# A change to a kernel

A Trainium2 kernel in raw Bass. Each change is traced through the code before it is run; then its result is given, and at the end why.

## The inputs

From the reference program:

~~~python
D_MODEL = 1024
BATCH = 1
SEQ = 2048
DEPTH = 2
CHUNK = 64
N_A_LAYERS = DEPTH // 2
N_B_LAYERS = DEPTH - N_A_LAYERS
RET_HEADS = 4
RET_QK_DIM = D_MODEL // RET_HEADS
RET_V_DIM = 2 * RET_QK_DIM
RET_WIDTH = RET_HEADS * RET_V_DIM
SWA_HEADS = 16
SWA_KV_HEADS = 2
SWA_GROUP = SWA_HEADS // SWA_KV_HEADS
SWA_HEAD_DIM = 64
SWA_WIDTH = SWA_HEADS * SWA_HEAD_DIM
WINDOW = 128
WINDOW_CHUNKS = WINDOW // CHUNK
ROPE_THETA = 10000.0
EPS = 1e-6
NEG_INF = -1e30
kernel_name = "yoco_retention_swa_sink_hybrid"
_drawn_inputs = setup_inputs
def setup_inputs(seed: int = 0) -> dict:
    key = jax.random.key(seed)
    ks = jax.random.split(key, 12)
    f32 = jnp.float32
    x = jax.random.normal(ks[0], (BATCH, SEQ, D_MODEL), f32)
    ret_norm = 1.0 + 0.02 * jax.random.normal(ks[1], (N_A_LAYERS, D_MODEL), f32)
    ret_w_in = jax.random.normal(ks[2], (N_A_LAYERS, D_MODEL, 2 * D_MODEL + 2 * RET_WIDTH), f32) * D_MODEL ** -0.5
    ret_w_out = jax.random.normal(ks[3], (N_A_LAYERS, RET_WIDTH, D_MODEL), f32) * RET_WIDTH ** -0.5
    kv_norm = 1.0 + 0.02 * jax.random.normal(ks[4], (D_MODEL,), f32)
    w_kv = jax.random.normal(ks[5], (D_MODEL, 2 * SWA_KV_HEADS * SWA_HEAD_DIM), f32) * D_MODEL ** -0.5
    swa_norm = 1.0 + 0.02 * jax.random.normal(ks[6], (N_B_LAYERS, D_MODEL), f32)
    swa_w_in = jax.random.normal(ks[7], (N_B_LAYERS, D_MODEL, 2 * SWA_WIDTH), f32) * D_MODEL ** -0.5
    swa_sinks = 2.0 + jax.random.normal(ks[8], (N_B_LAYERS, SWA_HEADS), f32)
    swa_w_out = jax.random.normal(ks[9], (N_B_LAYERS, SWA_WIDTH, D_MODEL), f32) * SWA_WIDTH ** -0.5
    final_norm = 1.0 + 0.02 * jax.random.normal(ks[10], (D_MODEL,), f32)
    return {"x": x, "ret_norm": ret_norm, "ret_w_in": ret_w_in, "ret_w_out": ret_w_out,
            "kv_norm": kv_norm, "w_kv": w_kv, "swa_norm": swa_norm, "swa_w_in": swa_w_in,
            "swa_sinks": swa_sinks, "swa_w_out": swa_w_out, "final_norm": final_norm}
def setup_inputs(seed=0):
    import zlib
    import numpy as np
    out = dict(_drawn_inputs(seed))
    spreads = {}
    factors = {'kv_norm': 8.0, 'swa_norm': 8.0, 'swa_sinks': 8.0, 'final_norm': 2.923}
    for name, (base, spread) in spreads.items():
        noise = np.random.default_rng([zlib.crc32(name.encode()), seed]).standard_normal(out[name].shape)
        drawn = base * np.exp(spread * noise) if base else spread * noise
        out[name] = __import__('jax').numpy.asarray(drawn.astype(out[name].dtype))
    for name, factor in factors.items():
        out[name] = (out[name] * factor).astype(out[name].dtype)
    return out
~~~

## The kernel

This version passes the check below. Parts that the changes do not touch are left out, as marked.

~~~python
from contextlib import ExitStack
import numpy as np
import concourse.bass as bass
from concourse import mybir
F32 = mybir.dt.float32
F32R = mybir.dt.float32r
I32 = mybir.dt.int32
ALU = mybir.AluOpType
ACT = mybir.ActivationFunctionType
AX_X = mybir.AxisListType.X
P = 128
SEQ, D = 2048, 1024
BT = 512
BLOCKS = SEQ // BT
TT = BT // P
KT = D // P
HEADS, DK, DV = 4, 256, 512
RC = 256
SH, SKV, SD = 16, 2, 64
CH = 64
NCH = BT // CH
EPS = 1e-6
X_ORDER = (4, 5, 6, 7, 0, 1, 2, 3)
NEG = -1e30
CHUNK = 2048
HEAD_CHUNKS = 8
POST_CHUNKS = 14
KV, Q0, Q1, O0 = 0, 1, 5, 10
GATE_CHUNK = [3, 3, 4, 4, 7, 7, 8, 9]
HALF_CHUNKS = (8, 9)
STEP_CHUNK = {0: 6, 3: 7, 7: 8, 10: 9, 12: 10, 15: 11}
BLOCK_CHUNKS = HEADS * HEAD_CHUNKS + POST_CHUNKS
class Count:
    def __init__(self, sem, head=0, post=0, unit=1, credit=0):
        self.sem, self.head, self.post = sem, head, post
        self.unit, self.credit = unit, credit
        self.total = HEADS * head + post
class Place:
    def __init__(self, section, b=0, h=None):
        self.section, self.b, self.h = section, b, h
    def __call__(self, c, n):
        if self.section == "start":
            return n * c.unit
        base = c.credit + n
        if self.section == "post":
            base += HEADS * c.head
        assert base > 0
        value = self.b * (c.total * c.unit) + base * c.unit
        if self.section == "head" and c.head:
            value = value + self.h * (c.head * c.unit)
        return value
def build(nc, x, x_t, stream, rope_a, rope_b, mask, ident, ret_cols, gains, sinks, fnorm, out):
    with ExitStack() as ctx:
        def sb(name, shape, dt=F32):
            return ctx.enter_context(nc.sbuf_tensor(name, shape, dt))
        def count(name, **kw):
            return Count(ctx.enter_context(nc.semaphore(name)), **kw)
        ps = ctx.enter_context(nc.psum_tensor("ps", [P, 8, 512], F32))
# ... lines 59 to 62 left out
        split_w = nc.dram_tensor("split_w", [BLOCK_CHUNKS * P, 2, CHUNK], F32, kind="Internal").ap()
# ... lines 64 to 67 left out
        kwin = sb("kwin", [P, SKV, 10, CH])
# ... lines 69 to 77 left out
        nprev = sb("nprev", [P, 1])
# ... lines 79 to 94 left out
        mx = sb("mx", [P, 4])
        mxs = sb("mxs", [P, 4])
        nm = sb("nm", [P, 2, 4])
# ... lines 98 to 120 left out
        qt = ff[:, 0:4096].rearrange("p (i n f c) -> p i n f c", i=2, n=NCH, f=4)
        sgt = ff[:, 4096:8192].rearrange("p (f t) -> p f t", f=KT)
        probs = ff[:, 8192:9216].rearrange("p (a j k) -> p a j k", a=2, j=4)
# ... lines 124 to 222 left out
        qk_masked = count("qk_masked", post=2)
        mx_done = count("row_max", post=16)
# ... lines 225 to 227 left out
        e_done = count("exps", post=16)
# ... lines 229 to 244 left out
        INITS, CONSTS = 6, 4
        passed = ctx.enter_context(nc.semaphore("waits_passed"))
        block = ctx.enter_context(nc.Block())
        def chunk_view(c, kt):
            return [w[c % 2].rearrange("p (k n) -> p k n", k=kt) for w in (whi, wlo)]
        def chunk_gain(n):
            c = n - HEADS * HEAD_CHUNKS
            if c < 0 or c >= O0:
                return None
            if c == KV:
                return 1, 0, KT, CHUNK
            if c in (Q0, Q0 + 1, Q1, Q1 + 1):
                return 2, 4 * ((c - Q0) % 2), 4, CHUNK
            return 2, 0, KT, CHUNK // 2 if c in HALF_CHUNKS else CHUNK
        @block.sync
        def _(sp):
            sp.dma_start(gain[:, :, :], gains).then_inc(gain_loaded.sem, 16)
            def width(n):
                return CHUNK // 2 if n - HEADS * HEAD_CHUNKS in HALF_CHUNKS else CHUNK
            def raw_source(n):
                post = n - HEADS * HEAD_CHUNKS
                row = n - (post > HALF_CHUNKS[0])
                first = CHUNK // 2 if post == HALF_CHUNKS[1] else 0
                return stream[row * P:(row + 1) * P, first:first + width(n)]
            def store_chunk(n):
                sp.wait_ge(w_ready[n % 2].sem, 16 * (n // 2 + 1))
                sp.dma_start(split_w[n * P:(n + 1) * P, :, 0:width(n)],
                             whl[n % 2][:, :, 0:width(n)].bitcast(F32)).then_inc(w_stored[n % 2].sem, 16)
            for n in range(BLOCK_CHUNKS):
# ... lines 274 to 276 left out
                if n == 0:
                    for dst, src in ((idt[:, :], ident), (rcol[:, :], ret_cols), (tri[:, :], mask), (sink[:, :, :], sinks)):
                        sp.dma_start(dst, src).then_inc(consts.sem, 16)
                if n >= 1:
                    store_chunk(n - 1)
            store_chunk(BLOCK_CHUNKS - 1)
            for i in range(2):
                sp.wait_ge(w_stored[i].sem, 16 * (BLOCK_CHUNKS // 2))
            def load_split(at, c, src, width):
                sp.wait_ge(w_used.sem, at(w_used, c - 1))
                sp.dma_start(whl[c % 2][:, :, 0:width].bitcast(F32), src).then_inc(w_ready[c % 2].sem, 16)
            with sp.Fori(1, BLOCKS) as b:
                with sp.Fori(0, HEADS) as h:
# ... lines 290 to 297 left out
        def _(pool):
# ... lines 299 to 302 left out
            pool.memset(ones[:, :], 1.0).then_inc(inits.sem, 1)
            pool.memset(nprev[:, :], NEG).then_inc(inits.sem, 1)
            pool.wait_ge(mhalf_set.sem, 1)
            pool.wait_ge(gain_loaded.sem, 16)
            def x_root(n):
                cols = slice(4, 16) if n else slice(0, 4)
                pool.wait_ge(xms_done.sem, n + 1)
                pool.tensor_tensor(xall[:, cols], xms[:, cols], mhalf[:, cols], ALU.pow).then_inc(xrstd_done.sem, 1)
            def h_root(at, n):
                pool.wait_ge(ms_done.sem, at(ms_done, n))
                pool.tensor_tensor(rstd[:, :], ms[:, :], mhalf[:, 0:4], ALU.pow).then_inc(rstd_done.sem, 1)
# ... lines 314 to 328 left out
            def o_root(at):
                pool.wait_ge(o_var.sem, at(o_var, 1))
                pool.tensor_tensor(ors[:, :], ov2[:, :], mhalf[:, 0:4], ALU.pow).then_inc(o_rstd.sem, 1)
# ... lines 332 to 359 left out
        def _(pe):
            def three(dst, lhs, rhs, start, stop):
                pe.matmul(dst, lhs[0], rhs[0], start=start, stop=False)
                pe.matmul(dst, lhs[0], rhs[1], start=False, stop=False)
                return pe.matmul(dst, lhs[1], rhs[0], start=False, stop=stop)
            def over_tokens(t, bank, c, width, xs, first_kt, kts, start, stop):
                w = chunk_view(c, kts)
                for k in range(kts):
                    tok = slice(t * P, (t + 1) * P)
                    mm = three(ps[:, bank, 0:width], [v[:, first_kt + k, tok] for v in xs],
                               [v[:, k, 0:width] for v in w], start and k == 0, stop and k == kts - 1)
                return mm
            xs = [xhi, xlo]
            def w_wait(at, c):
                pe.wait_ge(w_ready[c % 2].sem, at(w_ready[c % 2], c // 2 + 1))
            def next_rms_row(at, bank):
                pe.wait_ge(xdiag_done.sem, at(xdiag_done, 1))
                for t in range(TT):
                    mm = pe.matmul(ps[:, bank, t * P:(t + 1) * P], rdiag[:, t, :], idt[:, :], start=True, stop=True)
                mm.then_inc(xrow_mm.sem, 1)
            def one_block(b, first, last):
# ... lines 381 to 428 left out
                    def update(c, times=1):
                        for d in range(2):
                            for k in range(2):
                                t = 2 * c + k
                                mm = three(ps[:, 2 * c + d, :], [v[:, t, d * P:(d + 1) * P] for v in kthl],
                                           [v[:, t, :] for v in vhl], k == 0, k == 1)
                            if first and c == 0 and d == 0:
                                mm.then_inc(o_cross.sem, 1)
                        mm.then_inc(u_mm.sem, times)
                    def cross(t):
                        for d in range(2):
                            mm = three(ps[:, 4 + t, :], [v[:, d, t * P:(t + 1) * P] for v in qhl],
                                       [v[:, d, :] for v in rhl], d == 0, False)
                        return mm
                    def inner(t, alone=False):
                        c = t // 2
                        for k in range(t % 2 + 1):
                            mm = three(ps[:, 4 + t, :], [v[:, c, k, (t % 2) * P:(t % 2 + 1) * P] for v in shl],
                                       [v[:, 2 * c + k, :] for v in vhl], alone and k == 0, k == t % 2)
                        mm.then_inc(o_mm.sem, 1)
# ... lines 449 to 465 left out
                    def transpose_y(t):
                        pe.wait_ge(y_done.sem, at(y_done, t + 1))
                        for e in range(4):
                            tr = pe.transpose(ps[:, 4 + t, e * P:(e + 1) * P], on[:, t, e * P:(e + 1) * P], idt[:, :])
                        tr.then_inc(yt_mm.sem, 1)
# ... lines 471 to 493 left out
                if first:
                    one_head(0, True)
                with pe.Fori(1 if first else 0, HEADS) as h:
                    one_head(h)
# ... lines 498 to 507 left out
                for k in range(KT):
                    if k in (0, 4, 5, 6, 7):
                        pe.wait_ge(x_lo.sem, at(x_lo, max(k + 1, 4)))
                    for t in range(TT):
                        mm = three(ps[:, t, 0:256], [v[:, k, t * P:(t + 1) * P] for v in xs],
# ... lines 513 to 515 left out
                def query_tile(i, half, t):
                    mm = over_tokens(t, (4 if i == 0 else 0) + t, Q0 + half, BT, xs, 4 * half, 4, half == 0, half == 1)
                    if half == 1 and t < 3:
                        mm.then_inc(q2_mm.sem, 1)
                    elif t == 3:
                        mm.then_inc(w_used.sem, 1)
                def transpose_q(i, t):
                    pe.wait_ge(q2_rot.sem, at(q2_rot, 2 * (4 * i + t + 1)))
                    for f in range(4):
                        tr = pe.transpose(ps[:, (4 if i == 0 else 0) + t, f * P:(f + 1) * P],
                                          qrot[:, f * P:(f + 1) * P], idt[:, :])
                    tr.then_inc(q2_tr.sem, 1)
# ... lines 528 to 536 left out
                for t in range(TT):
                    mm = pe.matmul(ps[:, 1, t * P:(t + 1) * P], rdiag[:, t, :], idt[:, :], start=True, stop=True)
                mm.then_inc(rrow_mm.sem, 1)
                w_wait(at, Q0 + 2 - 1)
# ... lines 541 to 547 left out
                def gate_half(f, half):
                    c = GATE_CHUNK[f]
                    if half == 0 and GATE_CHUNK[f - 1] != c:
                        w_wait(at, c)
                    width = CHUNK // 2 if c in HALF_CHUNKS else CHUNK
                    w = [v[c % 2][:, 0:width].rearrange("p (k n) -> p k n", k=KT) for v in (whi, wlo)]
                    col = 0 if c in HALF_CHUNKS else (f % 2) * P
                    for k in range(4 * half, 4 * half + 4):
                        mm = three(ps[:, f % 4, :], [v[:, k, col:col + P] for v in w],
                                   [v[:, k, :] for v in xs], k == 0, k == KT - 1)
                    if half == 1:
                        mm.then_inc(g2_mm.sem if f in (0, 2, 4) else w_used.sem, 1)
                for f in range(4):
                    if f == 0:
                        pe.wait_ge(k_win.sem, at(k_win, 4))
                    if f == 1:
                        pe.wait_ge(rrow_done.sem, at(rrow_done, 1))
                    gate_half(f, 0)
                    gate_half(f, 1)
                    if f == 0:
                        transpose_q(0, 3)
                def scores(s):
                    i, n = divmod(s, NCH)
                    if n == 0:
                        pe.wait_ge(q2_out.sem, at(q2_out, 4 * (i + 1)))
                    if s >= 2:
                        pe.wait_ge(e_done.sem, at(e_done, s - 1))
                    step = 6 if n % 2 else 5
                    for r in range(2):
                        mm = pe.matmul(ps[:, 4 + s % 2, r * 256:(r + 1) * 256],
                                       qt[:, i, n, 2 * r:2 * r + 2, :].rearrange("p f c -> p (f c)"),
                                       kwin[:, :, n // 2:n // 2 + step + 1:step, :], start=True, stop=True)
                    mm.then_inc(qk.sem, 1)
                def transpose_p(s):
                    pe.wait_ge(p_done.sem, at(p_done, s + 1))
                    if s >= 1:
                        pe.wait_ge(pt_lo.sem, at(pt_lo, s))
                    for j in range(4):
                        tr = pe.transpose(ps[:, 6, j * P:(j + 1) * P], probs[:, s % 2, j, :], idt[:, :])
                    tr.then_inc(p_tr.sem, 1)
                def values(s):
                    n = s % NCH
                    pe.wait_ge(pt_lo.sem, at(pt_lo, s + 1))
                    if s >= 1:
                        pe.wait_ge(y2.sem, at(y2, 2 * s))
                    if s == 0:
                        pe.wait_ge(v_win.sem, at(v_win, 2))
                    three(ps[:, 7, :], [vwin[:, w, n % 2, n // 2, :] for w in range(2)],
                          [v[:, s % 2, :] for v in pthl], True, True).then_inc(pv.sem, 1)
                def window_out(n, half, t):
                    w = chunk_view(2 * half + n, 4)
                    for k in range(4):
                        mm = three(ps[:, 4 * n + t, :], [v[:, 4 * half + k, t * P:(t + 1) * P] for v in y2hl],
                                   [v[:, k, :] for v in w], half == 0 and k == 0, half == 1 and k == 3)
                    if t == 3:
                        mm.then_inc(w_used.sem, 1)
                    elif half == 1:
                        mm.then_inc(o2_mm.sem, 1)
                def filler(s):
                    if s == 0:
                        w_wait(at, Q1)
                    if s < 2:
                        pe.wait_ge(g2_scaled.sem, at(g2_scaled, 2 * s + 2))
                        query_tile(1, 0, 2 * s)
                        query_tile(1, 0, 2 * s + 1)
                    elif s < 6:
                        if s == 2:
                            w_wait(at, Q1 + 2 - 1)
                        query_tile(1, 1, s - 2)
                    elif s < 14:
                        f, half = divmod(s - 6 + 8, 2)
                        if half == 0:
                            pe.wait_ge(q2_out.sem, at(q2_out, f + 1))
                        gate_half(f, half)
                    else:
                        if s == 14:
                            w_wait(at, O0)
                            pe.wait_ge(y2_lo.sem, at(y2_lo, 4))
                        pe.wait_ge(g2_scaled.sem, at(g2_scaled, s - 14 + 5))
                        window_out(0, 0, s - 14)
                for s in range(16 + 2):
                    if s < 16:
                        scores(s)
                    if 4 <= s < 8:
                        transpose_q(1, s - 4)
                    if s >= 16:
                        filler(s)
                    if s >= 2:
                        values(s - 2)
                    if 1 <= s < 17:
                        transpose_p(s - 1)
                    if s < 16:
                        filler(s)
                w_wait(at, O0 + 2 - 1)
                pe.wait_ge(e_done.sem, at(e_done, 16))
                for t in range(TT):
                    if t == 2:
                        pe.wait_ge(pt_lo.sem, at(pt_lo, 16))
                    if t == 3:
                        pe.wait_ge(y2.sem, at(y2, 32))
                    window_out(1, 0, t)
                pe.wait_ge(y2_lo.sem, at(y2_lo, 8))
                for n in range(2):
                    w_wait(at, O0 + 3 + n - 1)
                    for t in range(TT):
                        window_out(n, 1, t)
                        if n == 0 and t == 3 and not last:
                            pe.wait_ge(h2_add.sem, at(h2_add, 1))
                            next_rms_row(at, 0)
            one_block(0, True, False)
            with pe.Fori(1, BLOCKS - 1) as b:
                one_block(b, False, False)
            one_block(BLOCKS - 1, False, True)
        @block.scalar
        def _(act):
            def square_sums(at, final):
                for t in range(TT):
                    if final:
                        act.wait_ge(h2_add.sem, at(h2_add, 5 + t))
                    act.activation(squares[:, t, :], hres[:, t, :], ACT.Square, accum_out=ssq[:, t:t + 1]).then_inc(sq_sum.sem, 1)
            def load_xt(i, blk):
                act.dma_start(xt[:, 4 * i:4 * i + 4, :],
                              x_t[bass.ds(blk * P, P), i * 4 * BT:(i + 1) * 4 * BT].rearrange("p (k t) -> p k t", k=4)
                              ).then_inc(xt_loaded[i].sem, 16)
            def load_ropes(blk):
                act.dma_start(cosa[:, :, :], rope_a[bass.ds(blk * P, P), :].rearrange("p (a t) -> p a t", a=2)).then_inc(ropes_loaded.sem, 16)
                act.dma_start(cosb[:, :, :], rope_b[bass.ds(blk * P, P), :].rearrange("p (a t) -> p a t", a=2)).then_inc(ropes_loaded.sem, 16)
            def load_x(blk):
                act.dma_start(hres[:, :, :], x[bass.ds(blk * BT, BT), :].rearrange("(t p) d -> p t d", p=P)).then_inc(x_loaded.sem, 16)
            def next_hi(at, half):
                act.wait_ge(xt_loaded[half].sem, at(xt_loaded[half], 1))
                for k in range(4 * half, 4 * half + 4):
                    act.activation(xhi[:, k, :], xt[:, k, :], ACT.Copy, scale=gain[:, 0, k:k + 1]).then_inc(x_hi.sem, 1)
            def load_rows(blk):
                act.dma_start(xtok, x[blk * BT:(blk + 1) * BT, :].rearrange("(t p) d -> p t d", p=P)).then_inc(xtok_loaded.sem, 16)
            def row_squares(blk):
                act.wait_ge(xtok_loaded.sem, 16 * blk)
                for t in range(TT):
                    ins = act.activation(xtok[:, t, :], xtok[:, t, :], ACT.Square, accum_out=xssq[:, 4 * blk + t:4 * blk + t + 1])
                ins.then_inc(xsq_sum.sem, 1)
# ... lines 688 to 700 left out
            def store_out(blk):
                for t in range(TT):
                    act.wait_ge(fin.sem, Place("post", blk)(fin, t + 1))
                    act.dma_start(out[bass.ds(blk * BT + t * P, P), :], hres[:, t, :]).then_inc(out_stored.sem, 16)
            def one_block(b, first, last):
                def one_head(h, seam=False):
                    at = Place("head", b, h)
                    col = lambda n: rcol[:, bass.ds(h * 16 + n, 1)]
                    st = state[:, bass.ds(h * (2 * DV), 2 * DV)]
                    act.wait_ge(o_mm.sem, at(o_mm, 0))
# ... lines 711 to 749 left out
                    def yt_to_hi(t):
                        act.wait_ge(yt_mm.sem, at(yt_mm, t + 1))
                        act.activation(ythl[0][:, :, t * P:(t + 1) * P], ps[:, 4 + t, :].rearrange("p (e c) -> p e c", e=4),
                                       ACT.Copy).then_inc(yt_hi.sem, 1)
                    act.wait_ge(o_bias.sem, at(o_bias, 1))
                    for t in range(TT):
                        act.activation(on[:, t, :], ps[:, 4 + t, :], ACT.Identity, scale=oscale[:, t:t + 1],
                                       bias=obias[:, t:t + 1]).then_inc(o_norm.sem, 1)
                    for t in range(TT):
                        if t < 3:
# ... lines 760 to 769 left out
                else:
                    one_head(0, True)
                    with act.Fori(1, HEADS) as h:
                        one_head(h)
# ... lines 774 to 777 left out
                square_sums(at, False)
                act.activation(kwin[:, :, 5, :], kwin[:, :, 9, :], ACT.Copy).then_inc(k_carry.sem, 1)
                act.wait_ge(k_parts.sem, at(k_parts, 2))
                act.wait_ge(v_carry.sem, at(v_carry, 1))
# ... lines 782 to 784 left out
                act.wait_ge(k_carry.sem, at(k_carry, 1))
                for g in range(SKV):
                    rows = slice(g * SD, (g + 1) * SD)
                    for odd in range(2):
                        act.activation(kwin[rows, g, 6 * odd:6 * odd + 4, :],
                                       ps[rows, 0, :].rearrange("p (t o c) -> p t o c", t=TT, o=2)[:, :, odd, :],
                                       ACT.Copy).then_inc(k_win.sem, 1)
                act.wait_ge(rrow_mm.sem, at(rrow_mm, 1))
                act.activation(rrow, ps[:, 1, :], ACT.Copy).then_inc(rrow_done.sem, 1)
                def store_q(i, t):
                    act.wait_ge(q2_tr.sem, at(q2_tr, 4 * i + t + 1))
                    act.activation(qt[:, i, 2 * t:2 * t + 2, :, :],
                                   ps[:, (4 if i == 0 else 0) + t, :].rearrange("p (f n c) -> p n f c", f=4, n=2),
                                   ACT.Copy, scale=SD ** -0.5).then_inc(q2_out.sem, 1)
                def gate_silu(f):
                    act.wait_ge(g2_scaled.sem, at(g2_scaled, f + 1))
                    act.activation(sgt[:, f, :], sgt[:, f, :], ACT.Silu).then_inc(g2_silu.sem, 1)
                for t in range(TT):
                    store_q(0, t)
                for f in range(4):
                    gate_silu(f)
                def split_y(f):
                    act.activation(y2hl[0][:, f, :], sgt[:, f, :], ACT.Copy).then_inc(y2_hi.sem, 1)
                for s in range(18):
                    if s < 16:
                        act.wait_ge(nm_done.sem, at(nm_done, s + 1))
                        if s >= 2:
                            act.wait_ge(p_tr.sem, at(p_tr, s - 1))
                        for j in range(4):
                            act.activation(probs[:, s % 2, j, :], ps[:, 4 + s % 2, j * P:(j + 1) * P], ACT.Exp, bias=nm[:, s % 2, j:j + 1],
                                           accum_out=esum[:, s % 2, j:j + 1])
                        act.wait_ge(sd_done.sem, at(sd_done, s + 1))
                        act.activation(esk[:, s % 2, :], sd[:, s % 2, :], ACT.Exp).then_inc(e_done.sem, 1)
                    if 4 <= s < 8:
                        store_q(1, s - 4)
                    if s >= 1 and s < 17:
                        act.wait_ge(p_tr.sem, at(p_tr, s))
                        if s >= 3:
                            act.wait_ge(pv.sem, at(pv, s - 2))
                        act.activation(pthl[0][:, (s - 1) % 2, :], ps[:, 6, :], ACT.Copy).then_inc(pt_hi.sem, 1)
                    if s == 16:
                        for f in range(4, 8):
                            gate_silu(f)
                    if s in (10, 11):
                        if s == 10:
                            act.wait_ge(y2.sem, at(y2, 16))
                        split_y(2 * (s - 10))
                        split_y(2 * (s - 10) + 1)
                    if s == 16:
                        if not last:
                            act.wait_ge(qk.sem, at(qk, 16))
                            load_xt(1, b + 1)
                            act.wait_ge(g2_scaled.sem, at(g2_scaled, 8))
                            load_ropes(b + 1)
# ... lines 839 to 843 left out
                if not last:
                    load_xt(0, b + 1)
                    next_hi(at, 1)
                    next_hi(at, 0)
                square_sums(at, True)
                if last:
                    store_out(b)
            one_block(0, True, False)
            with act.Fori(1, BLOCKS - 1) as b:
                one_block(b, False, False)
            one_block(BLOCKS - 1, False, True)
            act.wait_ge(out_stored.sem, 16 * (1 + 4 * BLOCKS))
        @block.vector
        def _(dve):
            def less_hi(dst, src, hi, c):
                return dve.tensor_tensor(dst, src, hi.bitcast(F32), ALU.subtract).then_inc(c.sem, 1)
            def scaled_less_hi(dst, src, scale, hi, c):
                return dve.scalar_tensor_tensor(dst, src, scale, hi.bitcast(F32), ALU.mult, ALU.subtract).then_inc(c.sem, 1)
            def mean_square(at, n, squares):
                dve.wait_ge(sq_sum.sem, at(sq_sum, squares))
                dve.tensor_scalar(ms[:, :], ssq[:, :], 1.0 / D, EPS, ALU.mult, ALU.add).then_inc(ms_done.sem, 1)
            def spread(root, c):
                dve.tensor_tensor(rdiag, ones[:, :].unsqueeze(1).broadcast_to([P, TT, P]),
                                  root[:, :].unsqueeze(2).broadcast_to([P, TT, P]), ALU.mult).then_inc(c.sem, 1)
            def next_root(at, blk):
                dve.tensor_copy(xrstd[:, :], xall[:, bass.ds(blk * 4, 4)]).then_inc(vcol_step.sem, 1)
                dve.wait_ge(vcol_step.sem, at(vcol_step, 1))
                dve.tensor_tensor(vcol[:, :, :], rcol[:, :].rearrange("p (h c) -> p h c", h=HEADS)[:, :, 0:4],
                                  xrstd[:, :].unsqueeze(1).broadcast_to([P, HEADS, 4]), ALU.mult).then_inc(vcol_done.sem, 1)
                spread(xrstd, xdiag_done)
            def scale_ropes(at, bank):
                dve.wait_ge(ropes_loaded.sem, at(ropes_loaded, 2))
                dve.wait_ge(xrow_mm.sem, at(xrow_mm, 1))
                dve.tensor_tensor(cosa[:, :, :], cosa[:, :, :], ps[:, bank:bank + 1, :].broadcast_to([P, 2, BT]),
                                  ALU.mult).then_inc(ropes_scaled.sem, 1)
            def next_lo(at, first, n):
                k = X_ORDER[n]
                dve.wait_ge(x_hi.sem, at(x_hi, first + n + 1))
                scaled_less_hi(xlo[:, k, :], xt[:, k, :], gain[:, 0, k:k + 1], xhi[:, k, :], x_lo)
            def split_chunk(n):
                dve.wait_ge(w_hi.sem, n + 1)
                if chunk_gain(n) is None:
                    ins = dve.tensor_tensor(wlo[n % 2], raw[n % 2][:, :], whi[n % 2].bitcast(F32), ALU.subtract)
                else:
                    norm, first_kt, kts, width = chunk_gain(n)
                    lo, hi, src = [v[:, 0:width].rearrange("p (k n) -> p k n", k=kts) for v in (wlo[n % 2], whi[n % 2], raw[n % 2])]
                    for k in range(kts):
                        ins = dve.scalar_tensor_tensor(lo[:, k, :], src[:, k, :], gain[:, norm, first_kt + k:first_kt + k + 1],
                                                       hi[:, k, :].bitcast(F32), ALU.mult, ALU.subtract)
                ins.then_inc(w_ready[n % 2].sem, 16)
            dve.memset(state[:, :], 0.0).then_inc(inits.sem, 1)
            dve.memset(kwin[:, :, :, :], 0.0).then_inc(inits.sem, 1)
            at = Place("start")
            split_chunk(0)
            for n in range(KT):
                next_lo(at, 0, n)
            dve.wait_ge(xsq_sum.sem, 1)
            dve.tensor_scalar(xms[:, 0:4], xssq[:, 0:4], 1.0 / D, EPS, ALU.mult, ALU.add).then_inc(xms_done.sem, 1)
            split_chunk(1)
            dve.wait_ge(consts.sem, 16 * CONSTS)
# ... lines 904 to 907 left out
            def norm_tile(blk, t, roots):
                dve.wait_ge(rstd_done.sem, Place("post", blk)(rstd_done, roots))
                dve.scalar_tensor_tensor(hres[:, t, :], hres[:, t, :], rstd[:, t:t + 1], fn[:, :],
                                         ALU.mult, ALU.mult).then_inc(fin.sem, 1)
            def final_norm(blk):
                dve.wait_ge(fn_loaded.sem, Place("post", blk)(fn_loaded, 1))
                for t in range(TT):
                    norm_tile(blk, t, 2)
            def one_block(b, first, last):
                def one_head(h, seam=False):
                    at = Place("head", b, h)
                    n0 = h * HEAD_CHUNKS if first else None
                    if first and h > 0:
                        split_chunk(n0 + 1)
                    col = lambda n, m=1: rcol[:, bass.ds(h * 16 + n, m)]
                    st = state[:, bass.ds(h * (2 * DV), 2 * DV)]
                    r_flat = [r.rearrange("p d e -> p (d e)") for r in rhl]
                    def rope(n, dst):
                        both = [P, 2, BT]
                        dve.tensor_tensor(rot, ps[:, 2 * n:2 * n + 2, :], cosa[:, 0:1, :].broadcast_to(both), ALU.mult).then_inc(rope_mul.sem, 1)
                        dve.tensor_tensor(sinp, ps[:, 2 * n:2 * n + 2, :], cosa[:, 1:2, :].broadcast_to(both), ALU.mult).then_inc(rope_mul.sem, 1)
                        dve.wait_ge(rope_mul.sem, at(rope_mul, 2 * n + 2))
                        dve.tensor_tensor(dst[:, 0, :], rot[:, 0, :], sinp[:, 1, :], ALU.subtract).then_inc(rope_rot.sem, 1)
                        dve.tensor_tensor(dst[:, 1, :], rot[:, 1, :], sinp[:, 0, :], ALU.add).then_inc(rope_rot.sem, 1)
                    dve.wait_ge(ropes_scaled.sem, at(ropes_scaled, 0))
                    dve.wait_ge(w_used.sem, at(w_used, 1))
# ... lines 934 to 967 left out
                    def state_update(c, times=1):
                        dve.wait_ge(u_mm.sem, at(u_mm, c + 1))
                        dve.wait_ge(r_lo.sem, at(r_lo, c + 1))
                        dve.scalar_tensor_tensor(st, st, col(12), ps[:, 2 * c:2 * c + 2, :].rearrange("p d e -> p (d e)"),
                                                 ALU.mult, ALU.add).then_inc(a_new.sem, times)
                    def statistics(t):
                        dve.wait_ge(o_mm.sem, at(o_mm, t + 1))
                        dve.bn_stats(bst[:, t, :], ps[:, 4 + t, :]).then_inc(o_stat.sem, 1)
                        dve.wait_ge(o_stat.sem, at(o_stat, t + 1))
                        dve.sem_inc(passed, 1)
                        dve.bn_aggr(mv[:, t, :], bst[:, t, :]).then_inc(o_mv.sem, 1)
# ... lines 979 to 992 left out
                    dve.wait_ge(o_var1.sem, at(o_var1, 1))
                    dve.tensor_scalar(ov2[:, :], ov[:, :], EPS, None, ALU.add).then_inc(o_var.sem, 1)
                    dve.wait_ge(o_rstd.sem, at(o_rstd, 1))
                    dve.tensor_tensor(oscale[:, :], ors[:, :], col(8, 4), ALU.mult).then_inc(o_scale.sem, 1)
                    dve.wait_ge(o_scale.sem, at(o_scale, 1))
                    dve.scalar_tensor_tensor(obias[:, :], mv[:, :, 0], -1.0, oscale[:, :], ALU.mult, ALU.mult).then_inc(o_bias.sem, 1)
                    def gate_y(t):
                        dve.wait_ge(o_norm.sem, at(o_norm, t + 1))
                        dve.wait_ge(g_silu.sem, at(g_silu, t + 1))
                        dve.tensor_tensor(on[:, t, :], on[:, t, :], sg[:, t, :], ALU.mult).then_inc(y_done.sem, 1)
                    def split_yt(t):
                        dve.wait_ge(yt_hi.sem, at(yt_hi, t + 1))
                        less_hi(ythl[1][:, :, t * P:(t + 1) * P], ps[:, 4 + t, :].rearrange("p (e c) -> p e c", e=4),
                                ythl[0][:, :, t * P:(t + 1) * P], yt_lo)
                    def add_to_h(n, t):
                        if t < 3:
                            dve.wait_ge(out_mm.sem, at(out_mm, 3 * n + t + 1))
                        else:
                            dve.wait_ge(w_used.sem, at(w_used, 7 + n))
                        cols = hres[:, t, n * 512:(n + 1) * 512]
                        dve.tensor_tensor(cols, cols, ps[:, 4 * n + t, :], ALU.add).then_inc(h_add.sem, 1)
                    if first:
                        split_chunk(n0 + 6)
                    if first and h == 3:
                        dve.wait_ge(xsq_sum.sem, 4)
                        dve.tensor_scalar(xms[:, 4:16], xssq[:, 4:16], 1.0 / D, EPS, ALU.mult, ALU.add).then_inc(xms_done.sem, 1)
                    dve.wait_ge(x_loaded.sem, at(x_loaded, 0))
                    gate_y(0)
# ... lines 1021 to 1040 left out
                else:
                    one_head(0, True)
                    with dve.Fori(1, HEADS) as h:
                        one_head(h)
                n0 = HEADS * HEAD_CHUNKS
                at = Place("post", b)
                dve.tensor_copy(vwin[SD:P, :, 0, 0, :], vwin[SD:P, :, 1, 3, :].bitcast(F32)).then_inc(v_carry.sem, 1)
                for k in range(KT):
                    dve.wait_ge(x_hi.sem, at(x_hi, k + 1))
# ... lines 1050 to 1065 left out
                dve.wait_ge(k_parts.sem, at(k_parts, 2))
                halves = lambda v, g: v.rearrange("p (g a c) -> p g a c", g=g, a=2)
                r, q = halves(qrot, 8), halves(qsin, 8)
                dve.tensor_tensor(r[:, :, 0, :], r[:, :, 0, :], q[:, :, 1, :], ALU.subtract).then_inc(k_rot.sem, 1)
                dve.tensor_tensor(r[:, :, 1, :], r[:, :, 1, :], q[:, :, 0, :], ALU.add).then_inc(k_rot.sem, 1)
                for t in range(TT):
                    dve.wait_ge(v2_hi.sem, at(v2_hi, t + 1))
# ... lines 1073 to 1075 left out
                dve.wait_ge(v2_lo.sem, at(v2_lo, 4))
                dve.tensor_copy(vwin[0:SD, :, 0], vwin[0:SD, :, 1].bitcast(F32)).then_inc(v_win.sem, 1)
                dve.tensor_copy(vwin[SD:P, :, 0, 1:4, :], vwin[SD:P, :, 1, 0:3, :].bitcast(F32)).then_inc(v_win.sem, 1)
                def rope_q(i, t):
                    m = 4 * i + t
# ... lines 1081 to 1090 left out
                    else:
                        dve.wait_ge(q2_rot.sem, at(q2_rot, 2 * m))
                    src = ps[:, (4 if i == 0 else 0) + t, :].rearrange("p (g c) -> p g c", c=32)
                    r, q = qrot, qsin
                    for dst, a in ((r, 0), (q, 1)):
                        dve.tensor_tensor(dst.rearrange("p (g c) -> p g c", c=32), src,
                                          cosb[:, a, t * 32:(t + 1) * 32].unsqueeze(1).broadcast_to([P, 16, 32]),
                                          ALU.mult).then_inc(q2_parts.sem, 1)
                    dve.wait_ge(q2_parts.sem, at(q2_parts, 2 * m + 2))
                    r, q = halves(r, 8), halves(q, 8)
                    dve.tensor_tensor(r[:, :, 0, :], r[:, :, 0, :], q[:, :, 1, :], ALU.subtract).then_inc(q2_rot.sem, 1)
                    dve.tensor_tensor(r[:, :, 1, :], r[:, :, 1, :], q[:, :, 0, :], ALU.add).then_inc(q2_rot.sem, 1)
                def scale_gate(f):
                    if f in (0, 2, 4):
                        dve.wait_ge(g2_mm.sem, at(g2_mm, f // 2 + 1))
                    else:
                        dve.wait_ge(w_used.sem, at(w_used, GATE_CHUNK[f] + 1))
                    dve.tensor_tensor(sgt[:, f, :], ps[:, f % 4, :], rrow, ALU.mult).then_inc(g2_scaled.sem, 1)
                for t in range(TT):
                    if first and t == 1:
                        split_chunk(n0 + 3)
                    rope_q(0, t)
                dve.wait_ge(rrow_done.sem, at(rrow_done, 1))
                if first:
                    split_chunk(n0 + 4)
                for f in range(4):
                    if first and f == 2:
                        split_chunk(n0 + Q1)
                    scale_gate(f)
                def row_max(s):
                    i, n = divmod(s, NCH)
                    src = ps[:, 4 + s % 2, :].rearrange("p (j k) -> p j k", j=4)
                    dve.wait_ge(qk.sem, at(qk, s + 1))
                    if n == 0:
                        dve.wait_ge(nprev_set.sem, at(nprev_set, 0))
                        dve.tensor_scalar(src[:, :, CH:2 * CH], src[:, :, CH:2 * CH], nprev[:, 0:1], None, ALU.add).then_inc(qk_masked.sem, 1)
                        dve.wait_ge(qk_masked.sem, at(qk_masked, i + 1))
                    if s >= 1:
                        dve.wait_ge(mxs_done.sem, at(mxs_done, s))
                        dve.wait_ge(sd_done.sem, at(sd_done, s))
                    dve.tensor_reduce(mx[:, :], src, AX_X, ALU.max).then_inc(mx_done.sem, 1)
                    dve.wait_ge(mx_done.sem, at(mx_done, s + 1))
                    dve.tensor_tensor(mxs[:, :], mx[:, :], sink[:, i, :], ALU.max).then_inc(mxs_done.sem, 1)
                    dve.wait_ge(mxs_done.sem, at(mxs_done, s + 1))
                    dve.tensor_scalar(nm[:, s % 2, :], mxs[:, :], -1.0, None, ALU.mult).then_inc(nm_done.sem, 1)
                    dve.tensor_tensor(sd[:, s % 2, :], sink[:, i, :], mxs[:, :], ALU.subtract).then_inc(sd_done.sem, 1)
                def probabilities(s):
                    dve.wait_ge(e_done.sem, at(e_done, s + 1))
                    if s >= 1:
                        dve.wait_ge(p_done.sem, at(p_done, s))
                    dve.tensor_tensor(den[:, :], esum[:, s % 2, :], esk[:, s % 2, :], ALU.add).then_inc(den_done.sem, 1)
                    dve.wait_ge(den_done.sem, at(den_done, s + 1))
                    dve.reciprocal(rinv[:, :], den[:, :]).then_inc(rinv_done.sem, 1)
                    dve.wait_ge(rinv_done.sem, at(rinv_done, s + 1))
                    dve.tensor_tensor(probs[:, s % 2], probs[:, s % 2], rinv[:, :].unsqueeze(2).broadcast_to([P, 4, P]), ALU.mult).then_inc(p_done.sem, 1)
                def split_pt(s):
                    dve.wait_ge(pt_hi.sem, at(pt_hi, s + 1))
                    less_hi(pthl[1][:, s % 2, :], ps[:, 6, :], pthl[0][:, s % 2, :], pt_lo)
                def gate(s):
                    i, n = divmod(s, NCH)
                    dve.wait_ge(pv.sem, at(pv, s + 1))
                    for g in range(SKV):
                        rows = slice(g * SD, (g + 1) * SD)
                        o = ps[rows, 7, :].rearrange("p (r g f c) -> p r g f c", r=2, g=2, f=2)[:, :, g]
                        to = (sgt if i == 0 else held)[rows, 0:4, n * CH:(n + 1) * CH].rearrange("p (r f) c -> p r f c", r=2)
                        if i == 0:
                            dve.tensor_tensor(to, o, to, ALU.mult).then_inc(y2.sem, 1)
                        else:
                            dve.tensor_copy(to, o).then_inc(y2.sem, 1)
                def split_y(f):
                    dve.wait_ge(y2_hi.sem, at(y2_hi, f + 1))
                    less_hi(y2hl[1][:, f, :], sgt[:, f, :], y2hl[0][:, f, :], y2_lo)
                for s in range(18):
# ... lines 1164 to 1182 left out
                    if first and s in STEP_CHUNK:
                        split_chunk(n0 + STEP_CHUNK[s])
                dve.memset(nprev[:, :], 0.0).then_inc(nprev_set.sem, 1)
                dve.wait_ge(y2.sem, at(y2, 32))
                dve.wait_ge(g2_silu.sem, at(g2_silu, 8))
# ... lines 1188 to 1200 left out
                def add_to_h2(n, t):
                    if t < 3:
                        dve.wait_ge(o2_mm.sem, at(o2_mm, 3 * n + t + 1))
                    else:
                        dve.wait_ge(w_used.sem, at(w_used, O0 + 3 + n))
                    cols = hres[:, t, n * 512:(n + 1) * 512]
                    dve.tensor_tensor(cols, cols, ps[:, 4 * n + t, :], ALU.add).then_inc(h2_add.sem, 1)
                for t in range(TT):
                    add_to_h2(0, t)
# ... lines 1210 to 1216 left out
                else:
                    def mean_square_of(t):
                        dve.wait_ge(sq_sum.sem, at(sq_sum, 5 + t))
                        dve.tensor_scalar(ms[:, t:t + 1], ssq[:, t:t + 1], 1.0 / D, EPS, ALU.mult, ALU.add).then_inc(ms_done.sem, 1)
                    add_to_h2(1, 0)
                    add_to_h2(1, 1)
# ... lines 1223 to 1232 left out
                    norm_tile(b, 3, 5)
            one_block(0, True, False)
            with dve.Fori(1, BLOCKS - 1) as b:
                one_block(b, False, False)
            one_block(BLOCKS - 1, False, True)
def tables():
    def rope(dim):
        inv = (1.0 / (np.float32(10000.0) ** (np.arange(0, dim, 2, dtype=np.float32) / np.float32(dim)))).astype(np.float32)
        ang = (np.arange(SEQ, dtype=np.float32)[:, None] * inv[None, :]).astype(np.float32)
        return np.cos(ang), np.sin(ang)
# ... lines 1243 to 1272 left out
    rows = inputs["swa_w_out"][0].reshape(SKV, SH // SKV, SD, D).transpose(1, 0, 2, 3).reshape(D, D)
# ... lines 1274 to 1289 left out
def kernel(**inputs):
    import concourse.bacc as bacc
    from concourse.bass_utils import run_bass_kernel_spmd as run
    nc = bacc.Bacc("TRN2", target_bir_lowering=False, num_devices=1, dynamic_dma_scratch_size=1024)
    given = {k: np.asarray(v) for k, v in inputs.items()}
    arrays = {k: np.ascontiguousarray(v) for k, v in lay_out(given).items()}
    arrays.update({k: np.ascontiguousarray(v, dtype=np.float32) for k, v in tables().items()})
    aps = {k: nc.dram_tensor(f"in_{k}", list(v.shape), F32, kind="ExternalInput").ap() for k, v in arrays.items()}
    res = nc.dram_tensor("out_0", [SEQ, D], F32, kind="ExternalOutput").ap()
    build(nc, out=res, **aps)
    r = run(nc, [{f"in_{k}": v for k, v in arrays.items()}], core_ids=[0])
    return r.results[0]["out_0"].reshape(1, SEQ, D)
~~~

## The check

Each version is built for the chip and then run in the instruction-level simulator with its race detector on. The run must end, and the outputs must be finite and agree with the reference within bounds. A version can fail by a data race, a semaphore race, a deadlock, NaN or inf, wrong values, a read of memory that it has not written, or a refusal by the build. The simulator fills memory that was never written with NaN and refuses most reads of bytes that still belong to an earlier tile. The race detector takes semaphore waits and drains, with what follows from them, as order. Queue order serves between TensorE's matmuls and transposes, except in the row-tile case below; on another engine it does not order a compute instruction's write after an earlier compute instruction's read, whatever the distance. It also counts as data races, when nothing orders them, two engines on one PSUM bank and 32-partition quadrant, reads included; two matmuls from different row tiles of one tiling mode into one bank and quadrant; and two Pool instructions in which different Q7 cores both read or both write the same 16 partitions, the cores being counted from each operand's start partition. A wait on an engine's compute instruction covers its earlier compute instructions. Most reads of SBUF or PSUM bytes last written under another tensor's name are refused, padding included.

## Change 1, to the kernel above

~~~diff
--- before.py
+++ after.py
@@ -574,9 +574,11 @@
                         pe.wait_ge(e_done.sem, at(e_done, s - 1))
                     step = 6 if n % 2 else 5
                     for r in range(2):
-                        mm = pe.matmul(ps[:, 4 + s % 2, r * 256:(r + 1) * 256],
-                                       qt[:, i, n, 2 * r:2 * r + 2, :].rearrange("p f c -> p (f c)"),
-                                       kwin[:, :, n // 2:n // 2 + step + 1:step, :], start=True, stop=True)
+                        for g in range(SKV):
+                            rows, at_r = slice(g * SD, (g + 1) * SD), (s % 2) * 256 + r * P
+                            mm = pe.matmul(ps[:, 4 + g, at_r:at_r + P],
+                                           qt[rows, i, n, 2 * r:2 * r + 2, :].rearrange("p f c -> p (f c)"),
+                                           kwin[rows, g, n // 2:n // 2 + step + 1:step, :], start=True, stop=True)
                     mm.then_inc(qk.sem, 1)
                 def transpose_p(s):
                     pe.wait_ge(p_done.sem, at(p_done, s + 1))
@@ -811,7 +813,7 @@
                         if s >= 2:
                             act.wait_ge(p_tr.sem, at(p_tr, s - 1))
                         for j in range(4):
-                            act.activation(probs[:, s % 2, j, :], ps[:, 4 + s % 2, j * P:(j + 1) * P], ACT.Exp, bias=nm[:, s % 2, j:j + 1],
+                            act.activation(probs[:, s % 2, j, :], ps[:, 4 + j % 2, (s % 2) * 256 + (j // 2) * P:(s % 2) * 256 + (j // 2 + 1) * P], ACT.Exp, bias=nm[:, s % 2, j:j + 1],
                                            accum_out=esum[:, s % 2, j:j + 1])
                         act.wait_ge(sd_done.sem, at(sd_done, s + 1))
                         act.activation(esk[:, s % 2, :], sd[:, s % 2, :], ACT.Exp).then_inc(e_done.sem, 1)
@@ -1119,16 +1121,17 @@
                     scale_gate(f)
                 def row_max(s):
                     i, n = divmod(s, NCH)
-                    src = ps[:, 4 + s % 2, :].rearrange("p (j k) -> p j k", j=4)
+                    src = ps[:, 4:6, (s % 2) * 256:(s % 2 + 1) * 256].rearrange("p g (r k) -> p r g k", r=2)
+                    pairs = lambda v: v.rearrange("p (r g) -> p r g", r=2)
                     dve.wait_ge(qk.sem, at(qk, s + 1))
                     if n == 0:
                         dve.wait_ge(nprev_set.sem, at(nprev_set, 0))
-                        dve.tensor_scalar(src[:, :, CH:2 * CH], src[:, :, CH:2 * CH], nprev[:, 0:1], None, ALU.add).then_inc(qk_masked.sem, 1)
+                        dve.tensor_scalar(src[:, :, :, CH:2 * CH], src[:, :, :, CH:2 * CH], nprev[:, 0:1], None, ALU.add).then_inc(qk_masked.sem, 1)
                         dve.wait_ge(qk_masked.sem, at(qk_masked, i + 1))
                     if s >= 1:
                         dve.wait_ge(mxs_done.sem, at(mxs_done, s))
                         dve.wait_ge(sd_done.sem, at(sd_done, s))
-                    dve.tensor_reduce(mx[:, :], src, AX_X, ALU.max).then_inc(mx_done.sem, 1)
+                    dve.tensor_reduce(pairs(mx[:, :]), src, AX_X, ALU.max).then_inc(mx_done.sem, 1)
                     dve.wait_ge(mx_done.sem, at(mx_done, s + 1))
                     dve.tensor_tensor(mxs[:, :], mx[:, :], sink[:, i, :], ALU.max).then_inc(mxs_done.sem, 1)
                     dve.wait_ge(mxs_done.sem, at(mxs_done, s + 1))
~~~

### Trace

1. The hunks, in order.
- Hunk 1, `scores(s)` on TensorE: each K=128 matmul becomes two K=64 matmuls, one per kv head `g`, with operands on partitions `g*64:(g+1)*64`. The output moves from bank `4 + s % 2`, 256 columns per `r`, to bank `4 + g`, columns `(s % 2)*256 + r*128`, 128 wide. `qk` is still incremented once, on the last matmul.
- Hunk 2, the exp loop on ScalarE: source becomes bank `4 + j % 2`, columns `(s % 2)*256 + (j // 2)*128`. Waits unchanged.
- Hunk 3, `row_max(s)` on VectorE: `src` becomes `ps[:, 4:6, (s % 2)*256:(s % 2 + 1)*256]` as `p r g k`; the mask add and the reduce use it; `mx` is viewed as `p r g`. Waits unchanged.

2. Do the layouts agree? Before, the column within a bank was `r*256 + g*128 + k`, so `j = 2r + g`. After, ScalarE reads `g = j % 2`, `r = j // 2`, the same `j`. `pairs` is `p (r g) -> p r g`, so `mx[:, 2r + g]` again lines up with `sink[:, i, :]` and `nm`. The mask slice `CH:2 * CH` is still the second window slot of each 128 columns. For s = 0, r = 1, g = 1: written at bank 5, columns 128:256; read for j = 3 at bank 5, columns 128:256. For s = 15, same pair: columns 384:512 on both sides. The indices match.

3. Do the values agree? `kwin[rows, g, ...]` is written only on rows `g*64:(g+1)*64` and the rest stays at the zero of `dve.memset(kwin[:, :, :, :], 0.0)`. The old K=128 product therefore summed only those 64 rows for head `g`; the new one contracts over exactly these. The slice `n // 2:n // 2 + step + 1:step` gives slots 0 and 5 for n = 0, slots 3 and 9 for n = 7: two slots of 64, a 128-column output. Every matmul has `start=True, stop=True`, so each overwrites and nothing depends on written-bits.

4. Are the operands legal? Stationary `qt[rows, ...]` is 64 by 128 and moving `kwin[rows, g, ...]` is 64 by 128; both start at partition 0 or both at 64, and the output starts at PSUM partition 0. The Trainium skill, "TensorE: Matmul & The Clock Gate", puts tile positions at 0/32/64/96, matching the operands' start partitions, which these satisfy. The VectorE `src` has three free dimensions with steps 128, 512 and 1 elements; its bank step stays within the partition row of `ps`. No refusal follows from the printed lines.

5. Do two row tiles meet in one bank? Row tile 0 (g = 0) writes only bank 4 and row tile 64 (g = 1) only bank 5, for every s and r. In this 64-row tiling mode no bank is written from two row tiles, so that conflict is closed by `ps[:, 4 + g, ...]`.

6. What protects the banks between steps? Before, step s owned bank `4 + s % 2` alone and TensorE waited with `if s >= 2: pe.wait_ge(e_done.sem, at(e_done, s - 1))`, meaning the exps of step s − 2, the last users of that bank, were complete. Step s − 1 lived in the other bank. After the change every step uses both banks 4 and 5 on all 128 partitions, the two parities differing only in columns 0:256 and 256:512. The Trainium skill, "PSUM — Partial Sum Buffer", states that two engines on the same bank and quadrant collide even at disjoint columns, and the check counts this as a data race.

7. The TensorE loop by hand, block 0.
- s = 0: `scores(0)` waits `q2_out` ≥ 4, writes banks 4 and 5 columns 0:256, `qk` = 1. `filler(0)` waits `w_ready` for Q1 and `g2_scaled` ≥ 2, and its `query_tile(1, 0, t)` writes banks 0 and 1.
- s = 1: `scores(1)` has n = 1 and s < 2, so it has no wait at all. It writes banks 4 and 5 columns 256:512.
- VectorE `row_max(0)`: waits `qk` ≥ 1, then the mask add reads and writes banks 4 and 5, then `tensor_reduce` reads them.
Is `scores(1)` ordered after `row_max(0)`? The VectorE counts TensorE has taken by then are `g2_scaled` ≥ 2 and the `w_ready` of `split_chunk(n0 + Q1)`; both come from the `for f in range(4)` loop that is printed before the `for s in range(18)` loop. Neither covers `row_max(0)`. Is `row_max(0)` ordered after `scores(1)`? Its printed waits are `qk` ≥ 1, `nprev_set` and `qk_masked`; `qk` ≥ 2 is not among them. The body of the VectorE step loop, lines 1164 to 1182, is left out and is not relied on. On the printed lines a TensorE write and VectorE accesses share banks 4 and 5 unordered.

8. The same question for ScalarE, whose exps are printed. The exps of s = 0 wait `nm_done` ≥ 1 only and read banks 4 and 5. `scores(1)` waits on neither `e_done` nor anything after it; the first TensorE wait downstream of those exps is `p_done` ≥ 1 in `transpose_p(0)`, which is issued after `scores(1)`. The pair is open in both directions as far as printed waits go.

9. Middle and last trips. `scores(8)` waits `q2_out` ≥ 8 and `e_done` ≥ 7, covering exps through step 6. Before it TensorE has waited `p_done` ≥ 7 in `transpose_p(6)` and `pt_lo` ≥ 6, which reach no further than step 6 exps. The exps of step 7 (`e_done` = 8) read columns 256:512 of both banks while `scores(8)` writes columns 0:256. `scores(15)` waits `e_done` ≥ 14 and overlaps the step 14 exps in the same manner. There is also a ScalarE–VectorE pair: `row_max(s + 1)` itself waits `qk`, `mxs_done` and `sd_done`, not `e_done`, so whether its reduce is ordered after the exps of step s, which read banks 4 and 5 too, rests on the left-out VectorE loop; reads against reads count too.

10. Remaining places. Semaphore counts are unchanged: one `qk` increment per step, 16 per block, so no wait loses its increment and no cycle is added. The `qk` increment sits on the last matmul, and matmuls complete in program order per the TensorE page. Before step 0, `q2_out` ≥ 4 covers `store_q(0, t)` reading banks 4 to 7, so the added write to bank 5 at s = 0 is ordered. After the loop, `pe.wait_ge(e_done.sem, at(e_done, 16))` precedes `window_out(1, 0, t)` into banks 4 and 5, which covers both.

11. Weighing. Layout, values, operands, row tiles and counts hold. The double buffering moved from separate banks to separate columns of shared banks while the waits still assume separate banks. The missing order is structural, present on every schedule and at every step, first at `scores(1)` of block 0 against `row_max(0)` and the step 0 exps. The forecast is a data race, a PSUM bank conflict on banks 4 and 5; a build refusal of the K=64 or four-dimensional operands is a lesser possibility.

Verdict before the run: it fails with a data race (chance of passing: 4 in 100).

### Result

The version failed with a data race.

~~~text
PsumBankConflict: PSUM bank conflict (core 0): PE WRITE(ps) and the earlier DVE READ(ps) both use PSUM bank 4, partitions 0-31, and nothing orders them: the earlier instruction is DVE instruction #332 and engine PE is only synchronized with DVE instructions through #328.
Prior Instruction I-8661 : DVE TensorReduce wait:S[qk_masked]>=1 out=[dt.float32@mx_set:[[4, 128], [1, 4]]] in=[dt.float32@ps_set+2048:[[4096, 128], [128, 2], [512, 2], [1, 128]]] op=AluOpType.max axis=AxisListType.X  update:S[row_max]++1
Current Instruction I-2245 :  PE Matmult out=[dt.float32@ps_set+2304:[[4096, 128], [1, 128]]] in=[dt.float32@kwin_set:[[1280, 64], [384, 2], [1, 64]], dt.float32@ff_set+256:[[10240, 64], [1, 128]]] start_tensor_calc=True stop_tensor_calc=True tile_size=(64, 128) tile_position=(0, 0) 
~~~

## Trying a fix

Step 7 found this fault. The `TensorReduce` with `S[qk_masked]>=1`, DVE #332, is in `row_max(0)`; PE was synchronized only through #328. The write at `ps_set+2304` is bank 4, column 256, hence `scores(1)` with r = 0, g = 0. `scores(s)` must wait for the exps of s - 1, which follow `row_max(s - 1)`.

~~~diff
--- before.py
+++ after.py
@@ -571,6 +571,6 @@
                     if n == 0:
                         pe.wait_ge(q2_out.sem, at(q2_out, 4 * (i + 1)))
-                    if s >= 2:
-                        pe.wait_ge(e_done.sem, at(e_done, s - 1))
+                    if s >= 1:
+                        pe.wait_ge(e_done.sem, at(e_done, s))
                     step = 6 if n % 2 else 5
                     for r in range(2):
~~~

`e_done` at s follows every exp of step s - 1, and `nm_done` puts those after its `row_max`. `row_max(s)` waits for `qk`, so VectorE and ScalarE reads do not overlap either. Counts stay unchanged and the two row tiles keep separate banks. The tighter handoff could deadlock if the left-out VectorE loop needs a later TensorE step before `row_max(s - 1)`; the printed transpose, filler and exp waits need none, so a pass is likely. Chance of passing: 90 in 100.

The patched version passed the check.

The run confirms that the patched wait orders the banks and that no deadlock follows; the patched version was not run on a chip. The patch cures the fault: `at(e_done, s)` puts each `scores(s)` after the exps of step s − 1, and the K=64 row tiles stay. It gives up the overlap of one step's score matmuls with the previous step's `row_max` and exps. The printed lines show no other place to mend.

## Why change 1 failed

The deciding rule is in the message and in the Trainium skill, "PSUM — Partial Sum Buffer": two engines may not use one bank and quadrant unordered, even at disjoint columns. Before the change, `4 + s % 2` gave neighbouring steps separate banks, so `if s >= 2` with `at(e_done, s - 1)` was enough. That page measures `PSUM_COLLISION` and wrong reads when accesses overlap, so a chip is exposed to the same harm whenever the matmul and the reduce overlap in time (not run).

The trace in hindsight. Steps 6 and 7 decided it and named the reported pair. Step 9 is false for its middle trip: "The exps of step 7 ... read ... while `scores(8)` writes". `q2_out` ≥ 8 comes from `store_q(1, 3)`, issued on ScalarE after the step 7 exps, so that wait covers them. Step 11's "at every step" falls with it: step 8 is ordered. Step 9's ScalarE–VectorE pair is ordered there too, since `row_max(8)` waits on `qk` from `scores(8)`; at the other steps it rests on the left-out VectorE loop, and the message does not report it. In the patched version it is ordered at every step. Step 3's "written only on rows" misses the carry `kwin[:, :, 5, :]`, which writes all rows, with zeros off the head's rows. Step 7 did not rely on the left-out VectorE loop; the message confirms the pair unordered. The patched version settles that the K=64 and four-dimensional operands build.

To carry over. When a change moves PSUM double buffering from separate banks to separate columns of shared banks, re-derive the writer's waits per bank and quadrant: the matmul of step s must then be ordered against every VectorE and ScalarE access of step s − 1, the mask add's write included, and not only against those of step s − 2. The patch does this by placing it after them.
